# A change to a kernel

A Trainium2 kernel in Tile. Each change is traced through the code before it is run; then its result is given, and at the end why.

## The inputs

From the reference program:

~~~python
D_MODEL = 1024
BATCH = 1
SEQ = 512
DEPTH = 1
REC_HEADS = D_MODEL // 256
REC_DK = 128
REC_DV = 128
REC_WIDTH = REC_HEADS * REC_DK
REC_VWIDTH = REC_HEADS * REC_DV
REC_CHUNK = 64
ATT_Q_HEADS = D_MODEL // 128
ATT_KV_HEADS = 2
ATT_HEAD_DIM = 64
ATT_QWIDTH = ATT_Q_HEADS * ATT_HEAD_DIM
ATT_KVWIDTH = ATT_KV_HEADS * ATT_HEAD_DIM
ATT_WINDOW = 128
ATT_BLOCK = 128
ROPE_THETA = 10000.0
MAX_POS_OFFSET = 512
D_FF = ((8 * D_MODEL // 3 + 127) // 128) * 128
CONV_K = 3
LN_EPS = 1e-5
RMS_EPS = 1e-6
DEEPNORM_ALPHA = (2 * DEPTH) ** 0.25
DEEPNORM_BETA = (8 * DEPTH) ** -0.25
SPLITS = [REC_WIDTH, REC_WIDTH, REC_WIDTH, REC_VWIDTH, REC_VWIDTH,
          ATT_QWIDTH, ATT_KVWIDTH, ATT_KVWIDTH, D_MODEL, D_MODEL]
D_IN = sum(SPLITS)
kernel_name = "hybrid_hgrn2_swa_sink_convffn_deepnorm_adaln"
_drawn_inputs = setup_inputs
def setup_inputs(seed: int = 0) -> dict:
    key = jax.random.key(seed)
    ks = jax.random.split(key, 21)
    nrm = lambda k, shape, scale: jax.random.normal(k, shape, jnp.float32) * scale
    x = nrm(ks[0], (BATCH, SEQ, D_MODEL), 1.0)
    c = nrm(ks[1], (BATCH, D_MODEL), 1.0)
    positions = (jnp.arange(SEQ, dtype=jnp.int32)[None, :]
                 + jax.random.randint(ks[2], (BATCH, 1), 0, MAX_POS_OFFSET, dtype=jnp.int32))
    w_ada = nrm(ks[3], (DEPTH, D_MODEL, 6 * D_MODEL), 0.5 * D_MODEL ** -0.5)
    b_ada = nrm(ks[4], (DEPTH, 6 * D_MODEL), 0.02)
    w_in = nrm(ks[5], (DEPTH, D_MODEL, D_IN), D_MODEL ** -0.5)
    rec_lower_bound = nrm(ks[6], (2, DEPTH + 1, REC_WIDTH), 1.0)
    rec_norm_g = 1.0 + nrm(ks[7], (DEPTH, REC_DV), 0.02)
    w_rec_branch = nrm(ks[8], (DEPTH, REC_VWIDTH, D_MODEL), DEEPNORM_BETA * REC_VWIDTH ** -0.5)
    attn_sink = nrm(ks[9], (DEPTH, ATT_Q_HEADS), 0.5)
    w_attn_branch = nrm(ks[10], (DEPTH, ATT_QWIDTH, D_MODEL), DEEPNORM_BETA * ATT_QWIDTH ** -0.5)
    w_out = nrm(ks[11], (DEPTH, D_MODEL, D_MODEL), DEEPNORM_BETA * D_MODEL ** -0.5)
    ln1_g = 1.0 + nrm(ks[12], (DEPTH, D_MODEL), 0.02)
    ln1_b = nrm(ks[13], (DEPTH, D_MODEL), 0.02)
    w_up = nrm(ks[14], (DEPTH, D_MODEL, 2 * D_FF), D_MODEL ** -0.5)
    conv_w = nrm(ks[15], (DEPTH, CONV_K, 2 * D_FF), CONV_K ** -0.5)
    conv_b = nrm(ks[16], (DEPTH, 2 * D_FF), 0.02)
    w_down = nrm(ks[17], (DEPTH, D_FF, D_MODEL), DEEPNORM_BETA * D_FF ** -0.5)
    ln2_g = 1.0 + nrm(ks[18], (DEPTH, D_MODEL), 0.02)
    ln2_b = nrm(ks[19], (DEPTH, D_MODEL), 0.02)
    return {"x": x, "c": c, "positions": positions, "w_ada": w_ada, "b_ada": b_ada,
            "w_in": w_in, "rec_lower_bound": rec_lower_bound, "rec_norm_g": rec_norm_g,
            "w_rec_branch": w_rec_branch, "attn_sink": attn_sink, "w_attn_branch": w_attn_branch,
            "w_out": w_out, "ln1_g": ln1_g, "ln1_b": ln1_b, "w_up": w_up, "conv_w": conv_w,
            "conv_b": conv_b, "w_down": w_down, "ln2_g": ln2_g, "ln2_b": ln2_b}
def setup_inputs(seed=0):
    import zlib
    import numpy as np
    out = dict(_drawn_inputs(seed))
    spreads = {}
    factors = {'b_ada': 3.208,
     'rec_lower_bound': 7.352,
     'rec_norm_g': 25.611,
     'attn_sink': 87.639,
     'ln1_g': 2.733,
     'conv_b': 5.636,
     'ln2_g': 25.185,
     'ln2_b': 24.374,
     'ln1_b': 6.144,
     'w_attn_branch': 2.773}
    for name, (base, spread) in spreads.items():
        noise = np.random.default_rng([zlib.crc32(name.encode()), seed]).standard_normal(out[name].shape)
        drawn = base * np.exp(spread * noise) if base else spread * noise
        out[name] = __import__('jax').numpy.asarray(drawn.astype(out[name].dtype))
    for name, factor in factors.items():
        out[name] = (out[name] * factor).astype(out[name].dtype)
    return out
~~~

## The kernel

This version passes the check below. Parts that the changes do not touch are left out, as marked.

~~~python
from contextlib import ExitStack
import concourse.bass as bass
import concourse.tile as tile
from concourse import mybir
from concourse.masks import make_identity
from concourse._compat import with_exitstack
F32 = mybir.dt.float32
F32R = mybir.dt.float32r
I32 = mybir.dt.int32
AF = mybir.ActivationFunctionType
ALU = mybir.AluOpType
AX = mybir.AxisListType
PSUM = bass.MemoryType.PSUM
P = 128
S = 512
D = 1024
KT = D // P
NTB = S // P
NH = 4
NG = 4
HD = 64
DFF = 2816
NFT = DFF // P
ALPHA = 2.0 ** 0.25
LN_EPS = 1e-5
RMS_EPS = 1e-6
NEG = -1.0e30
C_RQ, C_RFF, C_RFB, C_RI, C_RG = 0, 512, 1024, 1536, 2048
C_AQ, C_AK, C_GR, C_GA = 2560, 3072, 3328, 4352
TWO_PI = 6.283185307179586
# ... lines 31 to 33 left out
MAGIC = 12582912.0
PI_LIM = 3.1415925
# ... lines 36 to 42 left out
):
# ... lines 44 to 47 left out
    def dump(name, ap):
        if dbg is not None and name in dbg:
            nc.sync.dma_start(dbg[name], ap)
    cn = ctx.enter_context(tc.tile_pool(name="cn", bufs=1))
    wp = ctx.enter_context(tc.tile_pool(name="wp", bufs=4))
    big = ctx.enter_context(tc.tile_pool(name="big", bufs=1))
    ps = ctx.enter_context(tc.tile_pool(name="ps", bufs=3, space=PSUM))
    def mm_ps(name):
        return ps.tile([P, 512], F32, tag="mm", name=name, bufs=3)
    def sc_ps(name):
        return ps.tile([P, 512], F32, tag="sc", name=name, bufs=2)
    def at_ps(name):
        return ps.tile([P, 512], F32, tag="at", name=name, bufs=3)
    def w_tile():
        return wp.tile([P, 2048], F32, tag="raw", name="raw", bufs=2)
    def w_split(raw, o, n=1024):
        hi = wp.tile([P, 1024], F32R, tag="hi", name="w_hi")
        lo = wp.tile([P, 1024], F32R, tag="lo", name="w_lo")
        with tc.high_priority():
            nc.scalar.copy(hi[:, 0:n], raw[:, o:o + n])
            nc.vector.tensor_tensor(out=lo[:, 0:n], in0=raw[:, o:o + n], in1=hi[:, 0:n].bitcast(F32),
                                    op=ALU.subtract)
        return hi, lo
    def mm3(o, sh, sl, mh, ml, start, stop):
        nc.tensor.matmul(o, lhsT=sh, rhs=mh, start=start, stop=False)
        nc.tensor.matmul(o, lhsT=sh, rhs=ml, start=False, stop=False)
        nc.tensor.matmul(o, lhsT=sl, rhs=mh, start=False, stop=stop)
    u_hi = big.tile([P, KT, S], F32R, tag="ua", name="u_hi")
    u_lo = big.tile([P, KT, S], F32R, tag="ub", name="u_lo")
    rows = lambda ap: ap.rearrange("o (r p) -> (o r) p", p=P)
    w_in_k = w_in.rearrange("(k p) n -> p k n", p=P)
    w_ada_k = w_ada.rearrange("(k p) n -> p k n", p=P)
    ident = cn.tile([P, P], F32, name="ident")
    ones = cn.tile([P, 512], F32, name="ones")
    cols_a = cn.tile([P, 33], F32, name="cols_a")
    silu_c = cn.tile([P, 8], F32, name="silu_c")
    cols_b = [cn.tile([P, 88], F32, name=f"cols_b{i}") for i in range(2)]
    kp = tc.keep_in_program_order
    with tc.tile_pool(name="st", bufs=1) as st:
        rows_c = st.tile([24, P], F32, name="rows_c")
        b_col = st.tile([P, 16], F32, name="b_col")
        rows_a = st.tile([P, P], F32, name="rows_a")
# ... lines 90 to 97 left out
        SPLIT = [3] * 7 + [12]
# ... lines 99 to 102 left out
        for k0, nk in pieces:
            cs = slice(k0 * P, (k0 + nk) * P)
            t = st.tile([P, 2, KT, P], F32, tag="aw", name=f"aw{k0}", bufs=3)
# ... lines 106 to 109 left out
            t = st.tile([P, NTB, P], F32, tag="xq", name=f"xq{k0}", bufs=3)
            kp(nc.sync.dma_start(t, x_k[:, :, cs]))
            xq.append(t)
            t = st.tile([P, 3, 256], F32, tag="wq", name=f"wq{k0}", bufs=3)
            for g, col in enumerate((C_RFF, C_RFB, C_RQ)):
                kp(nc.sync.dma_start(t[:, g], w_in_k[:, k0, col:col + 256]))
            wq.append(t.rearrange("p g n -> p (g n)"))
        def warm_up(n):
            warm = at_ps("warm") if n else None
            for _ in range(n):
                kp(nc.tensor.matmul(warm[:, 0:WN], lhsT=ones[:, 0:P], rhs=ones[:, 0:WN], start=True, stop=True))
# ... lines 121 to 129 left out
        def small_columns():
            tp = sc_ps("tp_a")
            kp(nc.tensor.transpose(tp[:, 0:33], rows_a[0:33, :], ident[0:33, 0:33]))
            kp(nc.vector.tensor_copy(cols_a, tp[:, 0:33]))
        def prepare_w(p):
            k0, nk = pieces[p]
            parts = []
            for o in range(0, 768 * nk, 1024):
                n = min(1024, 768 * nk - o)
                hi = wp.tile([P, 1024], F32R, tag="hi", name="w_hi")
                lo = wp.tile([P, 1024], F32R, tag="lo", name="w_lo")
# ... lines 141 to 148 left out
        def prepare_x(p):
            k0, nk = pieces[p]
            xT = []
            for j in range(nk):
                xt = sc_ps(f"xt{k0}_{j}")
                for tb in range(NTB):
                    kp(nc.tensor.transpose(xt[:, tb * P:(tb + 1) * P], xq[p][:, tb, j * P:(j + 1) * P], ident))
                t = st.tile([P, S], F32, tag="xT", name=f"xT{k0}_{j}", bufs=4)
                kp(nc.scalar.copy(t, xt))
                xT.append(t)
            return xT
        def gather(p, between):
            accs = [st.tile([P, 2, P], F32, tag="acc", name=f"acc{p}_{i}", bufs=4) for i in range(2)]
# ... lines 162 to 173 left out
        def modulate(p, acc):
            pm = sc_ps(f"pm{p}")
            for h in range(2):
                o = pm[:, 2 * h:2 * h + 1]
                for i, a in enumerate(acc):
                    kp(nc.tensor.matmul(o, lhsT=a[:, h], rhs=ones[:, 0:1], start=(i == 0), stop=(i == len(acc) - 1)))
            return mod_cols(p, pm)
        def mod_cols(p, pm):
            mod = st.tile([P, 4], F32, tag="mod", name=f"mod{p}", bufs=2)
            for h in range(2):
                kp(nc.scalar.activation(mod[:, 2 * h:2 * h + 1], pm[:, 2 * h:2 * h + 1], AF.Identity,
                                     bias=b_col[:, 8 * h + p:8 * h + p + 1]))
            return mod
        def scale_shift(p, xT, mod):
            k0, nk = pieces[p]
            u32 = []
            for j in range(nk):
                k = k0 + j
                u32.append(st.tile([P, S], F32, tag="u32", name=f"u32_{k}", bufs=4))
                kp(nc.scalar.activation(u32[j], xT[j], AF.Identity, bias=mod[:, j:j + 1], scale=mod[:, 2 + j:3 + j]))
                kp(nc.scalar.copy(u_hi[:, k], u32[j]))
            return u32
        def lows(p, u32):
            k0, nk = pieces[p]
            for j in range(nk):
                k = k0 + j
                kp(nc.vector.tensor_tensor(out=u_lo[:, k], in0=u32[j], in1=u_hi[:, k].bitcast(F32), op=ALU.subtract))
        def w_split_late(raw):
            res = []
            for h in range(2):
                o = slice(1024 * h, 1024 * h + 1024)
                hi = wp.tile([P, 1024], F32R, tag="hi", name="w_hi")
                lo = wp.tile([P, 1024], F32R, tag="lo", name="w_lo")
                kp(nc.scalar.copy(hi, raw[:, o]))
                kp(nc.vector.tensor_tensor(out=lo, in0=raw[:, o], in1=hi.bitcast(F32), op=ALU.subtract))
                res.append((hi, lo))
            return res
        def first_mm(p, parts):
            k0, nk = pieces[p]
            for j in range(nk):
                k = k0 + j
                for lo_pass in range(2):
                    for g in range(3):
                        for f in range(2):
# ... lines 218 to 226 left out
                            yield
        acc = gather(0, lambda: None)
        warm_up(W3)
        xT = prepare_x(0)
# ... lines 231 to 234 left out
        for p in range(len(pieces)):
# ... lines 236 to 241 left out
            if more:
                nxt = prepare_w(p + 1)
                acc = gather(p + 1, lambda: lows(p, u32))
            else:
                lows(p, u32)
# ... lines 247 to 260 left out
    def proj_raw(col):
        raw = w_tile()
        nc.sync.dma_start(raw.rearrange("p (k n) -> p k n", n=256), w_in_k[:, :, col:col + 256])
        return raw
    def proj_fm(col, use):
        raw = proj_raw(col)
        parts = [w_split(raw, 1024 * h) for h in range(2)]
        for f in range(2):
            acc = mm_ps(f"fm{col}_{f}")
            for k in range(KT):
                hi, lo = parts[k // 4]
                o = (k % 4) * 256 + f * P
                mm3(acc, hi[:, o:o + P], lo[:, o:o + P], u_hi[:, k], u_lo[:, k], k == 0, k == KT - 1)
            use(f, acc)
    def proj_tm(col, use, parts=None):
        if parts is None:
            raw = proj_raw(col)
            parts = [w_split(raw, 1024 * h) for h in range(2)]
        for b in range(2):
            acc = mm_ps(f"tm{col}_{b}")
            for i in range(2):
                t = slice((2 * b + i) * P, (2 * b + i + 1) * P)
                for k in range(KT):
                    hi, lo = parts[k // 4]
                    o = (k % 4) * 256
                    mm3(acc[:, i * 256:(i + 1) * 256], u_hi[:, k, t], u_lo[:, k, t], hi[:, o:o + 256],
                        lo[:, o:o + 256], k == 0, k == KT - 1)
            use(b, acc.rearrange("p (i n) -> p i n", i=2))
    def ada_steps(col, done):
        acc = cn.tile([P, D], F32, tag="ada_acc", name=f"ada{col}")
# ... lines 291 to 303 left out
    def ada_row(name):
        def done(acc):
            g = cn.tile([P, D], F32, tag="ga", name=name)
            for j in range(2):
                pb = sc_ps(f"{name}_{j}")
                nc.tensor.matmul(pb, lhsT=ones[:, 0:P], rhs=acc[:, j * 512:(j + 1) * 512], start=True, stop=True)
                nc.scalar.activation(g[:, j * 512:(j + 1) * 512], pb, AF.Identity, bias=1.0)
            ga[name] = g
        return done
    mod2 = cn.tile([P, 2, KT], F32, name="mod2")
    def ada_col(i):
        def done(acc):
            pb = sc_ps(f"adac{i}")
            for j in range(KT):
                nc.tensor.matmul(pb[:, j:j + 1], lhsT=acc[:, j * P:(j + 1) * P], rhs=ones[:, 0:1],
                                 start=True, stop=True)
            nc.vector.tensor_copy(mod2[:, i], pb[:, 0:KT])
        return done
    def ada_gen():
        yield from ada_steps(2 * D, ada_row("ga1"))
        yield from ada_steps(3 * D, ada_col(0))
        yield from ada_steps(4 * D, ada_col(1))
    ada_it = ada_gen()
    def ada_next(n=1):
        for _ in range(n):
            next(ada_it, None)
    lbv = cols_a[:, 17:33].rearrange("p (d l h) -> p d l h", d=2, l=2)
    lb_e = cn.tile([P, 2, 2, NH], F32, name="lb_e")
    lb_m = cn.tile([P, 2, NH], F32, name="lb_m")
# ... lines 333 to 338 left out
    f_mul = cn.tile([P, 2, NH], F32, name="f_mul")
    f_add = cn.tile([P, 2, NH], F32, name="f_add")
    norm_col = cn.tile([P, 1], F32, name="norm_col")
# ... lines 342 to 346 left out
    yin = ph1.enter_context(tc.tile_pool(name="yin", bufs=1))
    o_tok = yin.tile([P, NTB, NH, P], F32, tag="oo", name="o_tok")
    rstat = yin.tile([P, NTB, NH], F32, name="rstat")
    v_rec = big.tile([P, NTB, 512], F32, tag="x0", name="v_rec")
    rgs = big.tile([P, NTB, 512], F32, tag="x1", name="rgs")
    with tc.tile_pool(name="mx", bufs=1) as mx:
        qk_raw = mx.tile([P, NTB, 10, HD], F32, name="qk_raw")
        v_att = mx.tile([P, NTB, P], F32, name="v_att")
        band = mx.tile([P, 3 * P], F32, name="band")
# ... lines 356 to 360 left out
        sink = mx.tile([P, 2 * NG], F32, name="sink")
        nc.gpsimd.dma_start(sink, attn_sink[0].partition_broadcast(P))
        def rotary_tables():
            cos2 = mx.tile([P, NTB, HD], F32, name="cos2")
            sin2 = mx.tile([P, NTB, HD], F32, name="sin2")
            pos_i = mx.tile([P, NTB], I32, name="pos_i")
            nc.gpsimd.dma_start(pos_i, positions[0].rearrange("(b p) -> p b", p=P))
            pos_f = mx.tile([P, NTB], F32, name="pos_f")
            nc.vector.tensor_copy(pos_f, pos_i)
            inv = mx.tile([P, 32], F32, name="inv")
            for i in range(32):
                nc.gpsimd.memset(inv[:, i:i + 1], float(10000.0 ** (-i / 32.0)))
            ang = mx.tile([P, NTB, 32], F32, name="ang")
            for b in range(NTB):
                nc.vector.tensor_scalar_mul(ang[:, b], inv, pos_f[:, b:b + 1])
            for shift, add, dst in ((0.0, 0.0, sin2), (0.25, TWO_PI / 4, cos2)):
                n = mx.tile([P, NTB, 32], F32, name="n", tag="n", bufs=2)
                r = mx.tile([P, NTB, 32], F32, name="r", tag="r", bufs=2)
                nc.vector.tensor_scalar(n, ang, 1.0 / TWO_PI, shift, ALU.mult, ALU.add)
                nc.vector.tensor_scalar_add(n, n, MAGIC)
                nc.vector.tensor_scalar_add(n, n, -MAGIC)
                nc.vector.scalar_tensor_tensor(out=r, in0=n, scalar=-PI_C1, in1=ang, op0=ALU.mult, op1=ALU.add)
                nc.vector.scalar_tensor_tensor(out=r, in0=n, scalar=-PI_C2, in1=r, op0=ALU.mult, op1=ALU.add)
                nc.vector.scalar_tensor_tensor(out=r, in0=n, scalar=-PI_C3, in1=r, op0=ALU.mult, op1=ALU.add)
                nc.vector.tensor_scalar(r, r, add, PI_LIM, ALU.add, ALU.min)
                nc.vector.tensor_scalar_max(r, r, -PI_LIM)
                nc.scalar.activation(dst[:, :, 32:64], r, AF.Sin)
            nc.vector.tensor_scalar_mul(sin2[:, :, 0:32], sin2[:, :, 32:64], -1.0)
            nc.vector.tensor_copy(cos2[:, :, 0:32], cos2[:, :, 32:64])
            return cos2, sin2
        def rope():
            qT = mx.tile([P, NTB, NG, P], F32, name="qT", bufs=1)
            kT = mx.tile([P, S], F32, name="kT", bufs=1)
            pk = at_ps("pk")
            for tb in range(NTB):
                raw = qk_raw[:, tb]
                m1 = mx.tile([P, 10, HD], F32, tag="m1", name="m1", bufs=1)
                m2 = mx.tile([P, 10, HD], F32, tag="m2", name="m2", bufs=1)
                rot = mx.tile([P, 5, 2, HD], F32, tag="rot", name="rot", bufs=1)
                cb = cos2[:, tb].unsqueeze(1).broadcast_to([P, 10, HD])
                nc.vector.tensor_tensor(out=m1, in0=raw, in1=cb, op=ALU.mult)
                for hf in range(2):
                    a, b = slice(32 * hf, 32 * hf + 32), slice(32 - 32 * hf, 64 - 32 * hf)
                    nc.vector.tensor_tensor(out=m2[:, :, a], in0=raw[:, :, b],
                                            in1=sin2[:, tb, a].unsqueeze(1).broadcast_to([P, 10, 32]), op=ALU.mult)
                nc.vector.tensor_tensor(out=rot[:, 0:4].rearrange("p g v d -> p v g d"),
                                        in0=m1[:, 0:8].rearrange("p (v g) d -> p v g d", g=4),
                                        in1=m2[:, 0:8].rearrange("p (v g) d -> p v g d", g=4), op=ALU.add)
                nc.vector.tensor_tensor(out=rot[:, 4], in0=m1[:, 8:10], in1=m2[:, 8:10], op=ALU.add)
                nc.tensor.transpose(pk[:, tb * P:(tb + 1) * P], rot[:, 4].rearrange("p v d -> p (v d)"), ident)
                pq = at_ps(f"pq{tb}")
                for g in range(NG):
                    nc.tensor.transpose(pq[:, g * P:(g + 1) * P], rot[:, g].rearrange("p v d -> p (v d)"), ident)
                nc.scalar.copy(qT[:, tb], pq.rearrange("p (g t) -> p g t", t=P))
            nc.scalar.copy(kT, pk)
            return qT, kT
        hp = tc.tile_pool(name="hp", bufs=1)
        hp_ctx = ExitStack()
        hp = hp_ctx.enter_context(hp)
        lvl_mask = hp.tile([P, 6, P], I32, name="lvl_mask")
        with tc.tile_pool(name="mk", bufs=1) as mk:
            xr = mk.tile([P, P], I32, name="xr")
            xs = mk.tile([P, P], I32, name="xs")
            xf = mk.tile([P, P], F32, name="xf")
            xg = mk.tile([P, P], F32, name="xg")
            nc.gpsimd.iota(xr, pattern=[[0, P]], base=0, channel_multiplier=1)
            nc.gpsimd.iota(xs, pattern=[[1, P]], base=0, channel_multiplier=0)
            kp(nc.vector.tensor_tensor(out=xr, in0=xr, in1=xs, op=ALU.bitwise_xor))
            nc.vector.tensor_copy(xf, xr)
            for i in range(6):
                nc.vector.tensor_scalar(xg, xf, float(2 ** i), None, ALU.is_ge)
                nc.vector.scalar_tensor_tensor(out=lvl_mask[:, i], in0=xf, scalar=float(2 ** (i + 1)), in1=xg,
                                               op0=ALU.is_lt, op1=ALU.mult)
        fs, qs = {}, {}
        def gate_f(d, h, acc):
            if d == 0:
                fs[h] = hp.tile([P, 2, S], F32, tag="fs", name=f"f{h}", bufs=2)
            th = hp.tile([P, S], F32, tag="th", name="th", bufs=2)
            nc.scalar.activation(th, acc, AF.Tanh, scale=0.5)
            nc.vector.tensor_scalar(fs[h][:, d], th, f_mul[:, d, h:h + 1], f_add[:, d, h:h + 1],
                                    ALU.mult, ALU.add)
        def silu_q(h, acc):
            qs[h] = hp.tile([P, S], F32, tag="qs", name=f"q{h}", bufs=2)
            th = hp.tile([P, S], F32, tag="th", name="th", bufs=2)
            nc.scalar.activation(th, acc, AF.Tanh, scale=0.5)
            nc.vector.scalar_tensor_tensor(out=qs[h], in0=th, scalar=1.0, in1=acc, op0=ALU.add, op1=ALU.mult)
            nc.vector.tensor_scalar_mul(qs[h], qs[h], 0.5 * P ** -0.5)
        def scan_head(h):
            f, q = fs[h], qs[h]
            kb = hp.tile([P, 2, S], F32, tag="kb", name=f"kb{h}")
            qb = hp.tile([P, 2, S], F32, tag="qb", name=f"qb{h}")
            ks = hp.tile([P, S], F32, tag="ks", name=f"ks{h}")
            sc = hp.tile([P, NTB, S], F32, tag="sc", name=f"sc{h}")
            part_sc = list(sc[:].ap[0])
            diag = bass.AP(sc.tensor, sc[:].offset, [part_sc, [S + P, NTB], [1, P]])
            nc.vector.tensor_scalar(kb, f, -1.0, 1.0, ALU.mult, ALU.add)
            nc.vector.tensor_add(ks, kb[:, 0], kb[:, 1])
            nc.vector.tensor_mul(qb[:, 0], q, f[:, 1])
            nc.vector.tensor_mul(qb[:, 1], q, f[:, 0])
            def halves(t, L):
                a = t[:]
                return bass.AP(a.tensor, a.offset, [list(a.ap[0]), [2 * L, S // (2 * L)], [S + L, 2], [1, L]])
            pd = sc_ps(f"pd{h}")
            for cc in range(NTB):
                t = slice(cc * P, (cc + 1) * P)
                nc.tensor.matmul(pd[:, t], lhsT=ks[:, t], rhs=q[:, t], start=True, stop=True)
            nc.scalar.copy(diag, pd.rearrange("p (c t) -> p c t", t=P))
            tot, L = f, 1
            while L <= 256:
                if L > 1:
                    Lh, blk = L // 2, S // L
                    n = 2 * blk
                    ta = tot[:]
                    part = list(ta.ap[0])
                    tq = bass.AP(ta.tensor, ta.offset + n + 1, [part, [-(n + 1), 2], [2, blk], [0, Lh]])
                    tk = bass.AP(ta.tensor, ta.offset + 1, [part, [n - 1, 2], [2, blk], [0, Lh]])
                    for t, m in ((kb, tk), (qb, tq)):
                        a = t[:]
                        e = bass.AP(a.tensor, a.offset, [list(a.ap[0]), [S + Lh, 2], [L, blk], [1, Lh]])
                        nc.vector.tensor_tensor(out=e, in0=e, in1=m, op=ALU.mult)
                    if L <= 128:
                        nt = hp.tile([P, 2, blk], F32, tag=f"tot{L}", name=f"tot{h}_{L}")
                        tv = tot.rearrange("p d (b e) -> p d b e", e=2)
                        nc.vector.tensor_tensor(out=nt, in0=tv[:, :, :, 0], in1=tv[:, :, :, 1], op=ALU.mult)
                        tot = nt
                if L <= 64:
                    pl = sc_ps(f"pl{h}_{L}")
                    kc = hp.tile([P, S], F32, tag="kc", name=f"kc{h}_{L}", bufs=3)
                    qc = hp.tile([P, S], F32, tag="qc", name=f"qc{h}_{L}", bufs=3)
                    for t, src in ((kc, kb), (qc, qb)):
                        nc.scalar.copy(t.rearrange("p (b e i) -> p b e i", e=2, i=L), halves(src, L))
                    for cc in range(NTB):
                        t = slice(cc * P, (cc + 1) * P)
                        nc.tensor.matmul(pl[:, t], lhsT=kc[:, t], rhs=qc[:, t], start=True, stop=True)
                    plv = pl.rearrange("p (c t) -> p c t", t=P)
                    if L < 64:
                        i = L.bit_length() - 1
                        nc.vector.copy_predicated(diag, lvl_mask[:, i].unsqueeze(1).broadcast_to([P, NTB, P]), plv)
                    else:
                        for a in range(2):
                            b = 1 - a
                            nc.scalar.copy(diag[64 * a:64 * a + 64, :, 64 * b:64 * b + 64],
                                           plv[64 * a:64 * a + 64, :, 64 * b:64 * b + 64])
                elif L == 128:
                    pl = sc_ps(f"pl{h}_{L}")
                    for s_ in range(NTB):
                        t_ = s_ ^ 1
                        nc.tensor.matmul(pl[:, s_ * P:(s_ + 1) * P], lhsT=kb[:, s_ % 2, s_ * P:(s_ + 1) * P],
                                         rhs=qb[:, t_ % 2, t_ * P:(t_ + 1) * P], start=True, stop=True)
                    for par in range(2):
                        nc.scalar.copy(
                            bass.AP(sc.tensor, sc[:].offset + (P if par == 0 else S),
                                    [part_sc, [2 * S + 2 * P, 2], [1, P]]),
                            pl.rearrange("p (a b t) -> p a b t", b=2, t=P)[:, :, par])
                else:
                    for hf in range(2):
                        pl = sc_ps(f"pl{h}_{L}_{hf}")
                        oh = 1 - hf
                        for j in range(2):
                            s_ = 2 * hf + j
                            nc.tensor.matmul(pl[:, j * 256:(j + 1) * 256], lhsT=kb[:, hf, s_ * P:(s_ + 1) * P],
                                             rhs=qb[:, oh, oh * 256:oh * 256 + 256], start=True, stop=True)
                        nc.scalar.copy(sc[:, 2 * hf:2 * hf + 2, oh * 256:oh * 256 + 256],
                                       pl.rearrange("p (j t) -> p j t", t=256))
                L *= 2
            po = sc_ps(f"po{h}")
            for tb in range(NTB):
                t = slice(tb * P, (tb + 1) * P)
                for s_ in range(NTB):
                    nc.tensor.matmul(po[:, t], lhsT=sc[:, s_, t], rhs=v_rec[:, s_, h * P:(h + 1) * P],
                                     start=(s_ == 0), stop=(s_ == NTB - 1))
            for tb in range(NTB):
                sq = hp.tile([P, P], F32, tag="sq", name="sq", bufs=2)
                nc.scalar.activation(sq, po[:, tb * P:(tb + 1) * P], AF.Square, accum_out=rstat[:, tb, h:h + 1])
            nc.scalar.copy(o_tok[:, :, h], po.rearrange("p (b d) -> p b d", d=P))
        def use_v(hh):
            return lambda b, a: nc.scalar.copy(v_rec[:, 2 * b:2 * b + 2, 256 * hh:256 * hh + 256], a)
        def use_kv(b, a):
            nc.scalar.copy(qk_raw[:, 2 * b:2 * b + 2, 8:10].rearrange("p b h d -> p b (h d)"), a[:, :, 0:128])
            nc.scalar.copy(v_att[:, 2 * b:2 * b + 2], a[:, :, 128:256])
        def use_q(i):
            return lambda b, a: nc.scalar.copy(
                qk_raw[:, 2 * b:2 * b + 2, 4 * i:4 * i + 4].rearrange("p b h d -> p b (h d)"), a)
        def use_rg(hh):
            def use(b, a):
                th = hp.tile([P, S], F32, tag="th", name="th", bufs=2)
                tv = th.rearrange("p (i n) -> p i n", i=2)
                nc.scalar.activation(tv, a, AF.Tanh, scale=0.5)
                nc.vector.scalar_tensor_tensor(out=rgs[:, 2 * b:2 * b + 2, 256 * hh:256 * hh + 256], in0=tv,
                                               scalar=1.0, in1=a, op0=ALU.add, op1=ALU.mult)
            return use
        for j in range(2):
            gate_f(0, j, first[j])
            gate_f(1, j, first[2 + j])
            silu_q(j, first[4 + j])
        proj_tm(C_RI, use_v(0), ri_parts)
        scan_head(0)
        scan_head(1)
        ada_next()
        proj_tm(C_AK, use_kv)
        ada_next()
        cos2, sin2 = rotary_tables()
        for i in range(2):
            proj_tm(C_AQ + 256 * i, use_q(i))
            ada_next()
        qT, kT = rope()
        for d, col in ((0, C_RFF), (1, C_RFB)):
            proj_fm(col + 256, lambda f, a, d=d: gate_f(d, 2 + f, a))
            ada_next()
        proj_fm(C_RQ + 256, lambda f, a: silu_q(2 + f, a))
        ada_next()
        proj_tm(C_RI + 256, use_v(1))
        ada_next()
        scan_head(2)
        scan_head(3)
        for hh in range(2):
            proj_tm(C_RG + 256 * hh, use_rg(hh))
            ada_next()
        dump("qk_raw", qk_raw)
        nc.vector.tensor_scalar(rstat, rstat, 1.0 / P, RMS_EPS, ALU.mult, ALU.add)
        nc.scalar.activation(rstat, rstat, AF.Sqrt)
        nc.vector.reciprocal(rstat, rstat)
        or_hi = or_lo = None
        or_hi = big.tile([P, NH, S], F32R, tag="x0", name="or_hi")
        for h in range(NH):
            for tb in range(NTB):
                nc.vector.scalar_tensor_tensor(out=o_tok[:, tb, h], in0=o_tok[:, tb, h],
                                               scalar=rstat[:, tb, h:h + 1],
                                               in1=rgs[:, tb, h * P:(h + 1) * P], op0=ALU.mult, op1=ALU.mult)
        or_lo = big.tile([P, NH, S], F32R, tag="x1", name="or_lo")
        for h in range(NH):
            pt = sc_ps(f"ort{h}")
            for tb in range(NTB):
                nc.tensor.transpose(pt[:, tb * P:(tb + 1) * P], o_tok[:, tb, h], ident)
            nc.scalar.activation(or_hi[:, h], pt, AF.Copy, scale=norm_col)
            nc.vector.scalar_tensor_tensor(out=or_lo[:, h], in0=pt, scalar=norm_col, in1=or_hi[:, h].bitcast(F32),
                                           op0=ALU.mult, op1=ALU.subtract)
        hp_ctx.close()
        grp_pool = ph1.enter_context(tc.tile_pool(name="grp", bufs=1, side="right"))
        gr = grp_pool.tile([P, KT, S], F32, name="gr")
        o_att = yin.tile([P, NG, S], F32, tag="oo", name="o_att")
        with tc.tile_pool(name="at", bufs=2) as at:
            for tb in range(NTB):
                lo_b, hi_b = max(tb - 1, 0), min(tb + 1, NTB - 1)
                nk = (hi_b - lo_b + 1) * P
                mo = (lo_b - tb + 1) * P
                po = None
                for kv in range(2):
                    s = at.tile([P, NG, 3 * P], F32, tag="s", name=f"s{tb}_{kv}")
                    st_ = at.tile([P, 4, NG], F32, tag="stat", name=f"stat{tb}_{kv}", bufs=3)
                    m_, l_, e_, n_ = st_[:, 0], st_[:, 1], st_[:, 2], st_[:, 3]
                    rw = slice(kv * HD, kv * HD + HD)
                    for g in range(NG):
                        pl = at_ps(f"as{tb}_{kv}_{g}")
                        nc.tensor.matmul(pl[:, 0:nk], lhsT=qT[rw, tb, g], rhs=kT[rw, lo_b * P:lo_b * P + nk],
                                         start=True, stop=True)
                        nc.vector.tensor_tensor_reduce(s[:, g, 0:nk], pl[:, 0:nk], band[:, mo:mo + nk], 1.0,
                                                       -3.0e38, ALU.add, ALU.max, m_[:, g:g + 1])
                    sk = sink[:, kv * NG:(kv + 1) * NG]
                    nc.vector.scalar_tensor_tensor(out=m_, in0=m_, scalar=HD ** -0.5, in1=sk, op0=ALU.mult, op1=ALU.max)
                    nc.vector.tensor_scalar_mul(n_, m_, -1.0)
                    nc.vector.tensor_sub(e_, sk, m_)
                    for g in range(NG):
                        nc.scalar.activation(s[:, g, 0:nk], s[:, g, 0:nk], AF.Exp, bias=n_[:, g:g + 1],
                                             scale=HD ** -0.5, accum_out=l_[:, g:g + 1])
                    nc.scalar.activation(e_, e_, AF.Exp)
                    nc.vector.tensor_add(l_, l_, e_)
                    nc.vector.reciprocal(l_, l_)
                    for g in range(NG):
                        nc.vector.tensor_scalar_mul(s[:, g, 0:nk], s[:, g, 0:nk], l_[:, g:g + 1])
                    if kv == 0:
                        po = at_ps(f"ao{tb}")
                    for b in range(lo_b, hi_b + 1):
                        pt = sc_ps(f"pt{tb}_{kv}_{b}")
                        for g in range(NG):
                            nc.tensor.transpose(pt[:, g * P:(g + 1) * P],
                                                s[:, g, (b - lo_b) * P:(b - lo_b + 1) * P], ident)
                        pT = at.tile([P, 512], F32, tag="pT", name="pT", bufs=4)
                        nc.scalar.copy(pT, pt)
                        nc.tensor.matmul(po[rw, :], lhsT=v_att[:, b, rw], rhs=pT, start=(b == lo_b),
                                         stop=(b == hi_b), tile_position=(0, kv * HD))
                nc.scalar.copy(o_att[:, :, tb * P:(tb + 1) * P], po.rearrange("p (g t) -> p g t", t=P))
            def use_gr(fp):
                return lambda f, a: nc.scalar.activation(gr[:, 2 * fp + f], a, AF.Tanh, scale=0.5)
            def branch(hi, lo, th_, tl_, j, nm):
                acc = mm_ps(nm)
                for k in range(4):
                    o = k * 256 + j * P
                    mm3(acc, hi[:, o:o + P], lo[:, o:o + P], th_[:, k], tl_[:, k], k == 0, k == 3)
                return acc
            for fp in range(4):
                proj_fm(C_GR + 256 * fp, use_gr(fp))
                ada_next()
            for f2 in range(2):
                raw = w_tile()
                for e in range(2):
                    n0 = f2 * 512 + e * 256
                    nc.sync.dma_start(raw[:, e * 1024:(e + 1) * 1024].rearrange("p (k n) -> p k n", n=256),
                                      w_rec[:, n0:n0 + 256].rearrange("(k p) n -> p k n", p=P))
                for e in range(2):
                    hi, lo = w_split(raw, 1024 * e)
                    for j in range(2):
                        k = 4 * f2 + 2 * e + j
                        acc = branch(hi, lo, or_hi, or_lo, j, f"yr{k}")
                        nc.vector.scalar_tensor_tensor(out=gr[:, k], in0=gr[:, k], scalar=1.0, in1=acc,
                                                       op0=ALU.add, op1=ALU.mult)
                ada_next()
    ada_next(20)
    if dbg is not None and "stop1" in dbg:
        dump("o_att", o_att)
        dump("gr", gr)
        return
    mg = ph1.enter_context(tc.tile_pool(name="mg", bufs=1))
    m_hi = mg.tile([P, KT, S], F32R, name="m_hi")
    m_lo = mg.tile([P, KT, S], F32R, name="m_lo")
    with tc.tile_pool(name="br", bufs=1) as br:
        gas = {}
        def use_ga(fp):
            def use(f, a):
                gt = br.tile([P, S], F32, tag="ga", name=f"ga{fp}_{f}", bufs=8)
                nc.scalar.activation(gt, a, AF.Tanh, scale=0.5)
                gas[2 * fp + f] = gt
            return use
        for fp in range(4):
            proj_fm(C_GA + 256 * fp, use_ga(fp))
        for i in range(2):
            rb = br.tile([P, P], F32, tag="rows_b", name=f"rows_b{i}", bufs=2)
            for q in range(2):
                j = 2 * i + q
                nc.gpsimd.dma_start(rb[44 * q:44 * q + 44], rows(conv_b if j == 0 else conv_w[0, j - 1:j]))
            tp = sc_ps(f"tp_b{i}")
            nc.tensor.transpose(tp[:, 0:88], rb[0:88, :], ident[0:88, 0:88])
            nc.scalar.copy(cols_b[i], tp[:, 0:88])
        oa_hi = br.tile([P, NG, S], F32R, name="oa_hi")
        oa_lo = br.tile([P, NG, S], F32R, name="oa_lo")
        for j in range(NG):
            nc.scalar.copy(oa_hi[:, j], o_att[:, j])
            nc.vector.tensor_tensor(out=oa_lo[:, j], in0=o_att[:, j], in1=oa_hi[:, j].bitcast(F32), op=ALU.subtract)
        for f2 in range(2):
            raw = w_tile()
            for e in range(2):
                for kv in range(2):
                    n0 = f2 * 512 + e * 256
                    nc.sync.dma_start(
                        raw[kv * HD:kv * HD + HD, e * 1024:(e + 1) * 1024].rearrange("p (g n) -> p g n", n=256),
                        w_att[kv * 256:kv * 256 + 256, n0:n0 + 256].rearrange("(g d) n -> d g n", d=HD))
            for e in range(2):
                hi, lo = w_split(raw, 1024 * e)
                for j in range(2):
                    k = 4 * f2 + 2 * e + j
                    gt = gas[k]
                    acc = branch(hi, lo, oa_hi, oa_lo, j, f"ya{k}")
                    nc.vector.scalar_tensor_tensor(out=gt, in0=gt, scalar=1.0, in1=acc, op0=ALU.add, op1=ALU.mult)
                    nc.vector.tensor_add(gt, gt, gr[:, k])
                    nc.scalar.activation(m_hi[:, k], gt, AF.Copy, scale=0.5)
                    nc.vector.scalar_tensor_tensor(out=m_lo[:, k], in0=gt, scalar=0.5,
                                                   in1=m_hi[:, k].bitcast(F32), op0=ALU.mult, op1=ALU.subtract)
    dump("m_hi", m_hi.bitcast(F32))
    u2p_ctx = ExitStack()
    x1a = [big.tile([P, 2, D], F32, tag=f"x{i}", name=f"x1a{i}") for i in range(2)]
    u2_hi = big.tile([P, KT, S], F32R, tag="ua", name="u2_hi")
    u2_lo = big.tile([P, KT, S], F32R, tag="ub", name="u2_lo")
    s2 = cn.tile([P, KT], F32, name="s2")
    b2 = cn.tile([P, KT], F32, name="b2")
    nc.vector.tensor_scalar_add(s2, mod2[:, 1], 1.0)
    nc.vector.tensor_mul(b2, s2, ln1b_col)
    nc.vector.tensor_add(b2, b2, mod2[:, 0])
    nc.vector.tensor_mul(s2, s2, ln1g_col)
    def layer_stats(pool, bst, name):
        mv = pool.tile([P, 4], F32, tag="mv", name=f"mv{name}")
        nc.vector.bn_aggr(mv[:, 0:2], bst)
        nc.vector.tensor_scalar_add(mv[:, 1:2], mv[:, 1:2], LN_EPS)
        nc.scalar.activation(mv[:, 2:3], mv[:, 1:2], AF.Sqrt)
        nc.vector.reciprocal(mv[:, 2:3], mv[:, 2:3])
        return mv
    with tc.tile_pool(name="l1", bufs=2) as l1:
        vec = {}
        for nm, ap in (("g1", ln1_g), ("b1", ln1_b)):
            vec[nm] = l1.tile([P, D], F32, name="v_" + nm, bufs=1)
            nc.gpsimd.dma_start(vec[nm], ap[0].partition_broadcast(P))
            nc.gpsimd.tensor_scalar_mul(vec[nm], vec[nm], ALPHA)
        for grp in range(2):
            accs = {}
            for k in range(KT):
                if k % 2 == 0:
                    raw = w_tile()
                    nc.sync.dma_start(raw.rearrange("p (k n) -> p k n", n=D),
                                      w_out[k * P:(k + 2) * P, :].rearrange("(k p) n -> p k n", p=P))
                hi, lo = w_split(raw, 1024 * (k % 2))
                for i in range(2):
                    t = slice((2 * grp + i) * P, (2 * grp + i + 1) * P)
                    for j in range(2):
                        if k == 0:
                            accs[i, j] = (mm_ps if j == 0 else at_ps)(f"wo{grp}{i}_{j}")
                        n = slice(j * 512, (j + 1) * 512)
                        mm3(accs[i, j], m_hi[:, k, t], m_lo[:, k, t], hi[:, n], lo[:, n], k == 0, k == KT - 1)
            for i in range(2):
                tb = 2 * grp + i
                xt = l1.tile([P, D], F32, tag="xr", name=f"xr{tb}")
                nc.gpsimd.dma_start(xt, x[tb * P:(tb + 1) * P, :])
                r = l1.tile([P, D], F32, tag="r", name=f"r{tb}")
                bst = l1.tile([P, 2, 6], F32, tag="bst", name=f"bst{tb}")
                for j in range(2):
                    n = slice(j * 512, (j + 1) * 512)
                    nc.vector.tensor_mul(r[:, n], accs[i, j], ga["ga1"][:, n])
                    nc.vector.scalar_tensor_tensor(out=r[:, n], in0=xt[:, n], scalar=ALPHA, in1=r[:, n],
                                                   op0=ALU.mult, op1=ALU.add)
                    nc.vector.bn_stats(bst[:, j], r[:, n])
                mv = layer_stats(l1, bst, f"a{tb}")
                nc.vector.scalar_tensor_tensor(out=mv[:, 3:4], in0=mv[:, 0:1], scalar=-1.0, in1=mv[:, 2:3],
                                               op0=ALU.mult, op1=ALU.mult)
                xn = l1.tile([P, D], F32, tag="xn", name=f"xn{tb}", bufs=1)
                u = l1.tile([P, KT, P], F32, tag="u2", name=f"u2_{tb}", bufs=1)
                t = slice(tb * P, (tb + 1) * P)
                for j in range(2):
                    n = slice(j * 512, (j + 1) * 512)
                    nc.scalar.activation(xn[:, n], r[:, n], AF.Identity, bias=mv[:, 3:4], scale=mv[:, 2:3])
                    pt = sc_ps(f"x1t{tb}_{j}")
                    for q in range(4):
                        nc.tensor.transpose(pt[:, q * P:(q + 1) * P], xn[:, (4 * j + q) * P:(4 * j + q + 1) * P], ident)
                    for q in range(4):
                        k = 4 * j + q
                        nc.scalar.activation(u[:, k], pt[:, q * P:(q + 1) * P], AF.Identity, bias=b2[:, k:k + 1],
                                             scale=s2[:, k:k + 1])
                    k4 = slice(4 * j, 4 * j + 4)
                    nc.vector.tensor_copy(u2_hi[:, k4, t], u[:, k4])
                    nc.vector.tensor_tensor(out=u2_lo[:, k4, t], in0=u[:, k4], in1=u2_hi[:, k4, t].bitcast(F32),
                                            op=ALU.subtract)
                x1 = x1a[tb // 2][:, tb % 2]
                nc.gpsimd.tensor_mul(x1, xn, vec["g1"])
                nc.gpsimd.tensor_add(x1, x1, vec["b1"])
    dump("u2_hi", u2_hi.bitcast(F32))
    ph1.close()
    ff = ctx.enter_context(tc.tile_pool(name="ff", bufs=2))
    g_hi = ff.tile([P, NFT, S], F32R, name="g_hi", bufs=1)
    g_lo = ff.tile([P, NFT, S], F32R, name="g_lo", bufs=1)
    cvb = [cols_b[0][:, 0:44], cols_b[0][:, 44:88], cols_b[1][:, 0:44], cols_b[1][:, 44:88]]
    def conv(acc, ft, nm):
        a = ff.tile([P, S], F32, tag=nm, name=f"{nm}{ft}")
        w = lambda i: cvb[i][:, ft:ft + 1]
        nc.scalar.activation(a, acc, AF.Identity, bias=w(0), scale=w(2))
        nc.vector.scalar_tensor_tensor(out=a[:, 1:S], in0=acc[:, 0:S - 1], scalar=w(1), in1=a[:, 1:S],
                                       op0=ALU.mult, op1=ALU.add)
        nc.vector.scalar_tensor_tensor(out=a[:, 0:S - 1], in0=acc[:, 1:S], scalar=w(3), in1=a[:, 0:S - 1],
                                       op0=ALU.mult, op1=ALU.add)
        return a
    def up_weights(i):
        raw = w_tile()
        rv = raw.rearrange("p (k v n) -> p k v n", v=2, n=P)
        for v in range(2):
            n0 = v * DFF + i * P
            nc.sync.dma_start(rv[:, :, v], w_up[:, n0:n0 + P].rearrange("(k p) n -> p k n", p=P))
        return [w_split(raw, 1024 * h) for h in range(2)]
    def up_mm(acc, parts, v, t):
        for k in range(KT):
            hi, lo = parts[k // 4]
            o = (k % 4) * 256 + v * P
            mm3(acc[:, t], hi[:, o:o + P], lo[:, o:o + P], u2_hi[:, k, t], u2_lo[:, k, t], k == 0, k == KT - 1)
    def glu(i, accs):
        cv = {v: conv(accs[v], v * NFT + i, "cg" if v else "cv") for v in (1, 0)}
        nc.scalar.activation(cv[1], cv[1], AF.Gelu_apprx_tanh)
        nc.vector.tensor_mul(cv[0], cv[0], cv[1])
        nc.scalar.copy(g_hi[:, i], cv[0])
        nc.vector.tensor_tensor(out=g_lo[:, i], in0=cv[0], in1=g_hi[:, i].bitcast(F32), op=ALU.subtract)
    ada2 = ada_steps(5 * D, ada_row("ga2"))
    accs, parts = {}, {}
    for i in range(2):
        parts[i] = up_weights(i)
        for v in (1, 0):
            accs[i, v] = at_ps(f"up{i}_{v}") if (i, v) == (1, 0) else mm_ps(f"up{i}_{v}")
    for hf in range(2):
        for i in range(2):
            for v in (1, 0):
                up_mm(accs[i, v], parts[i], v, slice(256 * hf, 256 * hf + 256))
    for i in range(2):
        glu(i, {v: accs[i, v] for v in range(2)})
    for i in range(2, NFT):
        pw = up_weights(i)
        if i >= 8:
            next(ada2, None)
        acc = {}
        for v in (1, 0):
            acc[v] = mm_ps(f"up{i}_{v}")
            up_mm(acc[v], pw, v, slice(0, S))
        glu(i, acc)
    vt = big.tile([P, 2, D], F32, tag="ua", name="vt")
    r2 = big.tile([P, NTB, D], F32, tag="ub", name="r2")
    for j, ap in enumerate((ln2_g, ln2_b)):
        nc.gpsimd.dma_start(vt[:, j], ap[0].partition_broadcast(P))
    bst2 = ff.tile([P, NTB, 2, 6], F32, name="bst2", bufs=1)
    def down_weights(f0, nf, n):
        raw = w_tile()
        rv = raw.rearrange("p (k n) -> p k n", n=512)
        nc.sync.dma_start(rv[:, 0:nf], w_down[f0 * P:(f0 + nf) * P, n].rearrange("(k p) n -> p k n", p=P))
        res = []
        for h in range(nf // 2):
            with tc.high_priority():
                nc.vector.tensor_tensor(out=rv[:, 2 * h:2 * h + 2], in0=rv[:, 2 * h:2 * h + 2],
                                        in1=ga["ga2"][:, n].unsqueeze(1).broadcast_to([P, 2, 512]), op=ALU.mult)
            res.append(w_split(raw, 1024 * h))
        return {f0 + i: (res[i // 2], slice((i % 2) * 512, (i % 2) * 512 + 512)) for i in range(nf)}
    def down_mm(acc, f, tb, w):
        (hi, lo), m = w
        t = slice(tb * P, (tb + 1) * P)
        mm3(acc, g_hi[:, f, t], g_lo[:, f, t], hi[:, m], lo[:, m], f == 0, f == NFT - 1)
    def resid(acc, tb, j, n):
        nc.vector.tensor_add(r2[:, tb, n], acc, x1a[tb // 2][:, tb % 2, n])
        nc.vector.bn_stats(bst2[:, tb, j], r2[:, tb, n])
    for j in range(2):
        n = slice(j * 512, (j + 1) * 512)
        acc = ([mm_ps(f"dn{j}_{tb}") for tb in range(2)] + [at_ps(f"dn{j}_2"), sc_ps(f"dn{j}_3")])
# ... lines 872 to 894 left out
_INS = ["x", "c", "positions", "w_ada", "b_ada", "w_in", "rec_lower_bound", "rec_norm_g", "w_rec_branch",
        "attn_sink", "w_attn_branch", "w_out", "ln1_g", "ln1_b", "w_up", "conv_w", "conv_b", "w_down",
        "ln2_g", "ln2_b"]
_OUTS = [((1, S, D), "float32")]
def kernel(**inputs):
# ... lines 900 to 906 left out
    for name in _INS:
        a = _np.ascontiguousarray(inputs[name])
        arrays[f"in_{name}_dram"] = a
        args.append(nc.dram_tensor(f"in_{name}_dram", a.shape, _mybir.dt.from_np(a.dtype), kind="ExternalInput").ap())
    for i, (shape, dtype) in enumerate(_OUTS):
        dt = _mybir.dt.from_np(_np.dtype(dtype))
        args.append(nc.dram_tensor(f"out_{i}_dram", shape, dt, kind="ExternalOutput").ap())
# ... lines 914 to 918 left out
~~~

## The check

Each version is built for the chip and then run in the instruction-level simulator with its race detector on. The run must end, and the outputs must be finite and agree with the reference within bounds. A version can fail by a data race, a semaphore race, a deadlock, NaN or inf, wrong values, a read of memory that it has not written, or a refusal by the build. The simulator fills memory that was never written with NaN and refuses most reads of bytes that still belong to an earlier tile. Tile gives a tile its slot at its first write; tiles of one tag take their slots in the order in which the code first writes them, while other ready work may be reordered; a deadlock over slots is found when the kernel is built.

## Change 1, to the kernel above

~~~diff
--- before.py
+++ after.py
@@ -556,21 +556,15 @@
         proj_tm(C_RI, use_v(0), ri_parts)
         scan_head(0)
         scan_head(1)
-        ada_next()
         proj_tm(C_AK, use_kv)
-        ada_next()
         cos2, sin2 = rotary_tables()
         for i in range(2):
             proj_tm(C_AQ + 256 * i, use_q(i))
-            ada_next()
-        qT, kT = rope()
+            qT, kT = rope()
         for d, col in ((0, C_RFF), (1, C_RFB)):
             proj_fm(col + 256, lambda f, a, d=d: gate_f(d, 2 + f, a))
-            ada_next()
-        proj_fm(C_RQ + 256, lambda f, a: silu_q(2 + f, a))
-        ada_next()
+            proj_fm(C_RQ + 256, lambda f, a: silu_q(2 + f, a))
         proj_tm(C_RI + 256, use_v(1))
-        ada_next()
         scan_head(2)
         scan_head(3)
         for hh in range(2):
@@ -665,7 +659,6 @@
                         nc.vector.scalar_tensor_tensor(out=gr[:, k], in0=gr[:, k], scalar=1.0, in1=acc,
                                                        op0=ALU.add, op1=ALU.mult)
                 ada_next()
-    ada_next(20)
     if dbg is not None and "stop1" in dbg:
         dump("o_att", o_att)
         dump("gr", gr)
@@ -683,6 +676,7 @@
             return use
         for fp in range(4):
             proj_fm(C_GA + 256 * fp, use_ga(fp))
+            ada_next()
         for i in range(2):
             rb = br.tile([P, P], F32, tag="rows_b", name=f"rows_b{i}", bufs=2)
             for q in range(2):
@@ -715,6 +709,7 @@
                     nc.scalar.activation(m_hi[:, k], gt, AF.Copy, scale=0.5)
                     nc.vector.scalar_tensor_tensor(out=m_lo[:, k], in0=gt, scalar=0.5,
                                                    in1=m_hi[:, k].bitcast(F32), op0=ALU.mult, op1=ALU.subtract)
+    ada_next(20)
     dump("m_hi", m_hi.bitcast(F32))
     u2p_ctx = ExitStack()
     x1a = [big.tile([P, 2, D], F32, tag=f"x{i}", name=f"x1a{i}") for i in range(2)]
~~~

### Trace

1. The diff, hunk by hunk.
- Hunk 1a: the `ada_next()` calls after `scan_head(1)`, `proj_tm(C_AK, ...)`, each `use_q` projection, each gate projection, the `silu_q` projection and `use_v(1)` are removed. Tags "ada_acc", "ga", PSUM tag "sc".
- Hunk 1b: `qT, kT = rope()` is indented into `for i in range(2)`, so it runs twice. It reads `qk_raw` [P, 4, 10, 64] and touches tags qT, kT, m1, m2, rot (bufs=1) and PSUM tag "at" (bufs=3).
- Hunk 1c: `proj_fm(C_RQ + 256, ... silu_q ...)` is indented into the `d` loop, so it runs twice. Tags "qs" (bufs=2), "th", "mm", "raw", "hi", "lo".
- Hunk 2: `ada_next(20)` is removed after the `mx` pool.
- Hunk 3: one `ada_next()` is added per `C_GA` projection.
- Hunk 4: `ada_next(20)` is added after the `br` pool.

2. Who writes `qk_raw`, and which heads?
- `use_kv` writes `qk_raw[:, 2*b:2*b+2, 8:10]`, for b = 0, 1: heads 8 and 9 of all four token blocks.
- `use_q(i)` writes `qk_raw[:, 2*b:2*b+2, 4*i:4*i+4]`: i = 0 gives heads 0 to 3, i = 1 gives heads 4 to 7.
- No other printed line writes it. Lines 356 to 360, between `band` and `sink`, are left out.

3. What does the first `rope()` read? On trip i = 0 it follows `use_q(0)` only. For tb = 0, `raw = qk_raw[:, 0]` and `tensor_tensor(out=m1, in0=raw, in1=cb)` reads all 10 heads, elements 0 to 639 of each partition. Written so far: elements 0 to 255 and 512 to 639. Elements 256 to 511 (heads 4 to 7) have no writer yet. The two `m2` products read `raw[:, :, b]` over the same 10 heads. tb = 1, 2 and 3 have the same gap.

4. Could scheduling place `use_q(1)` ahead of that read? Tile takes dependencies from traced order. The read is traced before the i = 1 write, so the write waits for the read (write after read). The read of heads 4 to 7 therefore precedes their write on every schedule.

5. What do those bytes hold? `mx` opens after `st` has closed. `qk_raw` needs 4 × 10 × 64 × 4 = 10,240 bytes per partition and is the first tile declared in `mx`. `st` held tag "aw" at 2 × 8 × 128 × 4 = 8,192 bytes × 3 slots, "xq" 2,048 × 3, "wq" 3,072 × 3, "xT" and "u32" 2,048 × 4 each, 55 KiB, all written across 128 partitions. `yin` takes about 8 KiB of freed space first. The exact address cannot be formed from the printed lines, but reuse of `st` bytes is likely. The simulator refuses most reads of bytes that still belong to an earlier tile. If the bytes were fresh, they would hold NaN.

6. Does the bad value reach the output? The second `rope()` runs after `use_q(1)`, reads all 10 written heads and rebinds `qT, kT`. Attention reads only the second pair. The final values would be right, so the fault lies in the read itself.

7. Slots for the doubled `rope()`. The first `qT` has four ScalarE writes and no reader, so it is released after them, and the second takes the single slot. `kT` behaves likewise. In "at", `pk` holds one slot while `pq0` to `pq3` rotate through two, each freed by `nc.scalar.copy(qT[:, tb], ...)`. The second `pk` has a slot free once earlier copies end. Same tags mean no growth in `mx`.

8. Doubled `silu_q`. Trip d = 0 allocates `qs[2]`, `qs[3]`, taking the slots that heads 0 and 1 freed after their scans. These tiles are written and scaled in place, with no later reader. Trip d = 1 allocates new ones in the freed slots with equal values, and `scan_head(2)` reads those. `fs[h]` is allocated only under `if d == 0`, so its two slots are as before.

9. The ada moves. `ada_steps` is partly left out, so its step count is not traced. `mod2` is first read at `tensor_scalar_add(s2, mod2[:, 1], 1.0)` and `ga["ga1"]` in `l1`, both traced after the new `ada_next(20)`. Calls before the change: 9 removed + 8 kept + 20 = 37. After: 8 + 4 + 20 = 32. Whether 32 exhausts the generator depends on the unseen lines. A default of 20 as a drain suggests it does, and the verdict does not rest on it.

10. Weighing. The certain fault is the first `rope()` reading `qk_raw` heads 4 to 7 before `use_q(1)` writes them (steps 3 and 4). It comes before anything in hunks 1c to 4. It should be reported as a read of unwritten or foreign bytes. A pass would need the discarded garbage to go unnoticed. The forecast is a failure on that read.

Verdict before the run: it reads memory that it has not written, or goes out of bounds (chance of passing: 10 in 100).

### Result

The version read memory that it had not written, or went out of bounds.

~~~text
RuntimeError: Attempt to read data for sbuf tensor qk_raw_644 (id: 112) accessed memory that's potentially conflicting with
  - aw5_147 (line 105, id: 32)
~~~

## Trying a fix

Step 3 of the trace found this fault: the first `rope()` reads `qk_raw` heads 4 to 7 before `use_q(1)` writes them. The message names `qk_raw_644` as the tensor read and `aw5_147` from line 105 as the earlier tile on its bytes. One `rope()` after the loop suffices. The doubled `silu_q` projection is the same slip in indentation.

~~~diff
--- before.py
+++ after.py
@@ -561,8 +561,8 @@
         for i in range(2):
             proj_tm(C_AQ + 256 * i, use_q(i))
-            qT, kT = rope()
+        qT, kT = rope()
         for d, col in ((0, C_RFF), (1, C_RFB)):
             proj_fm(col + 256, lambda f, a, d=d: gate_f(d, 2 + f, a))
-            proj_fm(C_RQ + 256, lambda f, a: silu_q(2 + f, a))
+        proj_fm(C_RQ + 256, lambda f, a: silu_q(2 + f, a))
         proj_tm(C_RI + 256, use_v(1))
         scan_head(2)
~~~

All ten heads of `qk_raw` are written before the single `rope()` reads them, and each gate and query tile is made once, as in the passing kernel. What stays new is the move of the `ada_next` calls: 32 instead of 37, the last 20 of them after `br`. `mod2` and `ga1` are still read later. The risk is left-out lines of `ada_steps` that hold tiles of a closed pool or need more than 32 steps; both look unlikely. Chance of passing: 85 in 100.

The patched version passed the check.

The run confirms that one `rope()` after both `use_q` projections closes the refused read; the patched version was not run on a chip. This cures the fault and gives up the doubled `rope()`, while the `ada_next` moves stay. No run tested the `silu_q` dedent alone, so its need is unproven. "32 instead of 37" is false: the earlier total is 36. The forecast's risk guessed at left-out lines of `ada_steps`.

## Why change 1 failed

The check decides it: the simulator refuses most reads of bytes that still belong to an earlier tile, this one among them, whether or not the value read is used later. Before the change, `rope()` stood after the loop, so `use_kv` and both `use_q` writes preceded it in traced order.

By the code, only the checker objects: the second `rope()` rebinds `qT, kT`, and nothing reads the first pair. A chip would likely just waste the work (not run).

The trace in hindsight. Steps 3 and 4 decided it. The result settles the doubt in step 5: the bytes belonged to an `st` tile and were not fresh.

Step 9 is false twice. "9 removed + 8 kept + 20 = 37": the removed calls number 1 + 1 + 2 + 2 + 1 + 1 = 8, so the total is 36. "A default of 20": the default is `n=1`, and 20 is a passed argument. The patched version's pass shows that 32 calls suffice.

Step 5 guessed the address overlap and relied on left-out lines for the `aw` writes. Step 9 rested on the unseen `ada_steps`.

To carry over. When lines are deleted from the end of a loop body, check the indentation of the statement that follows. If a reader of a whole tile has slid into the loop that fills it slice by slice, list the slices written at the first trip against those read.
